# A change to a kernel

A Trainium2 kernel in raw Bass. Each change is traced through the code before it is run; then its result is given, and at the end why.

## The inputs

From the reference program:

~~~python
D_MODEL = 2048
BATCH = 1
SEQ = 256
DEPTH = 1
CTX_LEN = 256
GRID_W = 64
EPS = 1e-6
N_MOD = 6
CONV_DIM = 2048
CONV_WIDTH = 31
DN_HEADS = 16
DN_DK = 128
DN_DV = 128
DN_QK = DN_HEADS * DN_DK
DN_V = DN_HEADS * DN_DV
SHORT_CONV = 5
CHUNK = 64
PEER_HEADS = 8
PEER_KEYS = 128
PEER_EXPERTS = PEER_KEYS * PEER_KEYS
PEER_QDIM = 256
PEER_HALF = PEER_QDIM // 2
PEER_TOPK = 16
PEER_BLOCK = 128
COL_GLU = 2 * CONV_DIM
COL_QKV = 2 * DN_QK + DN_V
COL_Z = DN_V
COL_AB = 4 * DN_HEADS
COL_BR = 2 * D_MODEL
IN_COLS = COL_GLU + COL_QKV + COL_Z + COL_AB + COL_BR
BRANCH_WIDTH = 1024
N_BRANCH = 3
A_HEADS = 8
A_KEY = 128
A_VAL = BRANCH_WIDTH // A_HEADS
A_FDIM = A_HEADS * A_KEY
A_CHUNK = 64
B_HEADS = 8
B_HDIM = BRANCH_WIDTH // B_HEADS
B_CONV = 4
B_C = 8.0
C_HDIM = 64
C_HEADS = BRANCH_WIDTH // C_HDIM
C_GROUPS = 2
C_STATE = 128
C_CONV = 4
C_CHUNK = 128
C_CONV_DIM = BRANCH_WIDTH + 2 * C_GROUPS * C_STATE
IN_COLS_2 = sum(SPLITS)
_first_inputs = second_inputs
def setup_inputs(seed=0):
    out = dict(first_inputs(seed))
    for name, value in second_inputs(seed + 1).items():
        if name != "x":
            out[name + "_2"] = value
    return out
def setup_inputs(seed=0):
    import zlib
    import numpy as np
    out = dict(_drawn_inputs(seed))
    spreads = {}
    factors = {'conv_b': 3.73,
     'conv_ln_g': 2.973,
     'conv_ln_b': 5.666,
     'dn_norm_g': 3.004,
     'ssd_d_2': 28.961}
    for name, (base, spread) in spreads.items():
        noise = np.random.default_rng([zlib.crc32(name.encode()), seed]).standard_normal(out[name].shape)
        drawn = base * np.exp(spread * noise) if base else spread * noise
        out[name] = jnp.asarray(drawn.astype(out[name].dtype))
    for name, factor in factors.items():
        out[name] = (out[name] * factor).astype(out[name].dtype)
    return out
~~~

## The kernel

This version passes the check below. Parts that the changes do not touch are left out, as marked.

~~~python
import concourse.bass as bass
from concourse import mybir
from contextlib import ExitStack
P = 128
D = 2048
KT = D // P
L = 256
EPS = 1e-6
SLOTS = 4
HEADS = 16
SHORT = 5
WIDTH = 31
ROWW = 64
# ... lines 14 to 31 left out
def flat(ap):
    return ap.rearrange("p s c -> p (s c)")
class Core:
    def __init__(self, nc, ctx, inputs):
        self.nc, self.i = nc, inputs
        sb = lambda name, shape: ctx.enter_context(nc.sbuf_tensor(name, shape, F32))
        sem = lambda name: ctx.enter_context(nc.semaphore(name))
        at = -(-nc.sbuf_base // 32) * 32
        self.arena = sb("arena", [P, 200, L])
        self.rounded = [nc.alloc_sbuf_tensor_at(f"rounded{q}", [P, 4, L], F32R, offset=at + q * 4 * L * 4)
                        for q in range(50)]
# ... lines 43 to 45 left out
        self.ident, self.ones = self.cst[:, 0:P], self.cst[:, P:2 * P]
# ... lines 47 to 49 left out
        self.eps, self.neg_a = sb("eps", [P, 2]), sb("neg_a", [P, 1])
        self.gst = sb("gst", [P, 4, 2])[:]
        self.ps = [ctx.enter_context(nc.psum_tensor(f"bank{b}", [P, 512], F32)) for b in range(8)]
# ... lines 53 to 58 left out
        self.tile_done, self.tile_out = sem("tile_done"), sem("tile_out")
        self.tokens_in, self.taps_in, self.eps_set = sem("tokens_in"), sem("taps_in"), sem("eps_set")
        self.raw_loaded = [sem(f"weights_in_raw{r}") for r in range(2)]
        self.hi_done, self.lo_done, self.half_done = sem("weights_hi"), sem("weights_lo"), sem("half_multiplied")
        self.saved = sem("x_saved")
# ... lines 64 to 70 left out
    def sem(self, stage, name):
        if stage not in self.stage_sems:
            taken = self.stage_sems[stage] = []
            def finish():
                self.nc.clear_and_free_semaphores(taken)
                self.nc.all_engine_barrier()
            stage.callback(finish)
        self.stage_sems[stage].append(self.nc.alloc_semaphore(name))
        return self.stage_sems[stage][-1]
    def t(self, slot, n):
        return self.arena[:, slot:slot + n, :]
    def r(self, slot, n):
        return self.rounded[slot // 4][:, slot % 4:slot % 4 + n, :]
    def raw(self, r):
        return self.ring(r)
    def staged(self, part, b):
        return self.r(16 + 8 * b + 4 * part, 4).rearrange("p s c -> p (s c)")
# ... lines 88 to 91 left out
    def col(self, name):
        a, b = COL_AT[name]
        return self.cols[:, a:b]
# ... lines 95 to 104 left out
def linear(k, name, w, tiles, rhs, n, evac_on, evac, following=None, side=None, following3=None):
    nc = k.nc
    side = side or {}
    s0, e0 = k.seq, k.evacs
# ... lines 109 to 112 left out
        block = stage.enter_context(nc.Block())
# ... lines 114 to 160 left out
            def _(act):
                evacuate(act)
                if "scalar" in side:
                    side["scalar"](act)
            if "vector" in side:
                @block.vector
                def _(dve):
                    side["vector"](dve)
        else:
            @block.vector
            def _(dve):
                evacuate(dve)
            if "scalar" in side:
                @block.scalar
                def _(act):
                    side["scalar"](act)
        if "gpsimd" in side:
            @block.gpsimd
            def _(pool):
                side["gpsimd"](pool)
    k.seq += tiles
    k.evacs += tiles
def split(k, name, src, hi, lo, slots=KT, saves=0):
    with ExitStack() as stage:
        high, low = k.sem(stage, f"{name}_high"), k.sem(stage, f"{name}_low")
        block = stage.enter_context(k.nc.Block())
        @block.scalar
        def _(act):
            if saves:
                act.wait_ge(k.saved, 16 * saves)
            for q in range(0, slots, 4):
                act.activation(k.r(hi + q, 4), k.t(src + q, 4), ACT.Copy).then_inc(high, 1)
        @block.vector
        def _(dve):
            for q in range(0, slots, 4):
                dve.wait_ge(high, q // 4 + 1)
                dve.tensor_tensor(k.r(lo + q, 4), k.t(src + q, 4), k.r(hi + q, 4), ALU.subtract).then_inc(low, 1)
# ... lines 198 to 227 left out
        sem = k.raw_loaded[r] if following is None else k.slot_loaded[r]
        sp.dma_start(k.ring(r), src[r]).then_inc(sem, 16)
def linear3(k, name, w, tiles, hi, lo, evac_on, evac, following3=None, side=None, pairs=False, following=None):
    nc = k.nc
    side = side or {}
    s, e0 = k.raws, k.evacs
# ... lines 234 to 236 left out
        block = stage.enter_context(nc.Block())
        @block.sync
        def _(sp):
            if "sync" in side:
                side["sync"](sp)
            load_raw(k, sp, w, tiles, s)
            load_next(k, sp, following, following3, s + tiles)
# ... lines 244 to 281 left out
        def _(act):
            def make(g, r, first):
                for q in range(2):
                    make_high(k, act, g, r, q, s, first)
            engine(act, make, evac_on == "scalar")
        @block.vector
        def _(dve):
            def make(g, r, first):
                for q in range(2):
                    make_low(k, dve, g, r, q, s)
            engine(dve, make, evac_on == "vector")
# ... lines 293 to 300 left out
        sem = lambda n: k.sem(stage, n)
# ... lines 302 to 304 left out
        both = k.silu_c[:].rearrange("p (b t) -> p t b", b=2)
        block = stage.enter_context(nc.Block())
# ... lines 307 to 327 left out
        def _(pool):
            pool.memset(k.eps[:, 0:1], EPS).then_inc(k.eps_set, 1)
            pool.memset(k.eps[:, 1:2], P * EPS).then_inc(k.eps_set, 1)
        @block.scalar
        def _(act):
            act.wait_ge(k.eps_set, 2)
            act.wait_ge(cols_in, 32)
            act.activation(k.silu_c[:], k.cols[:, 0:32], ACT.Silu).then_inc(silu_done, 1)
            with act.Fori(0, NCH // 2) as pair:
                for a in range(2):
                    act.wait_ge(step, pair * 8 + 4 * (a + 1))
                    act.copy(rows_of(bass.ds(pair * 4 + 2 * a, 2)), k.ps[4 + a][0:2, 0:CH]).then_inc(kept, 1)
        @block.vector
        def _(dve):
            b0 = COL_AT["b_mod"][0]
            dve.wait_ge(turned, 1)
            for m, mod in enumerate((k.mod_x[:, 0:32], k.mod_c[:])):
                columns = k.ps[0][:, 0:64].rearrange("p (j m) -> p j m", m=2)[:, :, m]
                dve.tensor_tensor(mod, columns, k.cols[:, b0:b0 + 32], ALU.add).then_inc(out_done, 1)
            dve.wait_ge(out_done, 2)
            for gain, scale in ((k.gain1[:, 0:16], k.mod_x[:, 16:32]), (k.gain1[:, 16:32], k.mod_c[:, 16:32])):
                dve.scalar_tensor_tensor(out=gain, in0=scale, scalar=1.0, in1=k.col("norm1_g"), op0=ALU.add,
                                         op1=ALU.mult).then_inc(out_done, 1)
# ... lines 351 to 375 left out
def rms_norm(k, name, src, dst, tmp, n, parts, wait_tokens=False):
    nc = k.nc
    with ExitStack() as stage:
        sem = lambda s: k.sem(stage, f"{name}_{s}")
        squared, added, root, inverse, scaled, written = (sem(s) for s in (
            "squared", "added", "root", "inverse", "scaled", "written"))
        block = stage.enter_context(nc.Block())
# ... lines 383 to 399 left out
        def _(pe):
            for t in range(KT):
                pe.wait_ge(squared, t + 1)
                pe.matmul(k.ps[0][:, 0:n], k.ones[:], tmp(t % 2), start=(t == 0),
                          stop=(t == KT - 1)).then_inc(added, 1)
        @block.scalar
        def _(act):
            act.wait_ge(added, KT)
            act.activation(k.rstd[:, 0:n], k.ps[0][:, 0:n], ACT.Sqrt, bias=k.eps[:, 0:1],
                           scale=1.0 / D).then_inc(root, 1)
            for t in range(KT):
                act.wait_ge(scaled, t + 1)
                for a, b, gain, shift in parts:
                    bias = shift[:, t:t + 1] if shift is not None else 0.0
                    act.activation(dst(t, a), tmp(t % 2)[:, a:b], ACT.Identity, bias=bias,
                                   scale=gain[:, t:t + 1]).then_inc(written, 1)
# ... lines 416 to 419 left out
    first = 2 * D // CH * 4
    piece = lambda p: flat(k.t(160 + 8 * (p % 2), 8))
    sums = [flat(k.t(176 + 2 * a, 2)) for a in range(2)]
# ... lines 423 to 446 left out
        dst = k.t(144, 16).rearrange("p s (r w) -> p s r w", w=ROWW)
# ... lines 448 to 496 left out
def channel_norm(k, name, tile, tiles, per_sum, n, scale, bias, tmp0, before=None, after=None, beside=None):
    nc = k.nc
    tmp = lambda r: k.t(tmp0 + 2 * r, 2).rearrange("p s c -> p (s c)")[:, 0:n]
    sums = 4 // per_sum
    bank = (lambda r: k.ps[r]) if per_sum == 1 else (lambda r: k.ps[0])
    nafter = 2 if after is not None else 1
    with ExitStack() as stage:
        sem = lambda s: k.sem(stage, f"{name}_{s}")
        activated, squared, summed, root, inverse, scaled = (sem(s) for s in (
            "activated", "squared", "summed", "root", "inverse", "scaled"))
        block = stage.enter_context(nc.Block())
# ... lines 508 to 527 left out
        def _(pe):
            with pe.Fori(0, tiles // 4) as g:
                for r in range(4):
                    pe.wait_ge(squared, g * 4 + (r + 1))
                    mm = pe.matmul(bank(r)[:, 0:n], k.ones[:], tmp(r), start=(r % per_sum == 0),
                                   stop=(r % per_sum == per_sum - 1))
                    if r % per_sum == per_sum - 1:
                        mm.then_inc(summed, 1)
        @block.scalar
        def _(act):
            with act.Fori(0, tiles // 4) as g:
                if before is not None:
                    for r in range(4):
                        act.activation(tile(g * 4 + r), tile(g * 4 + r), before).then_inc(activated, 1)
                for r in range(sums):
                    act.wait_ge(summed, g * sums + (r + 1))
                    act.activation(tmp(r), bank(r * per_sum)[:, 0:n], ACT.Sqrt, bias=bias,
                                   scale=scale).then_inc(root, 1)
                if beside is not None:
                    beside(act, g)
# ... lines 548 to 570 left out
K_PAIRS = [tuple((80, 2, 16, 2 * p + b) for b in range(2)) for p in range(8)]
V_PAIRS = [tuple((112, 2, 32, 2 * p + b) for b in range(2)) for p in range(8)]
Q_PAIRS = [tuple((160, 1, 0, 2 * p + b) for b in range(2)) for p in range(8)]
K_FIRST = 6
def query_stage(k, w, hi, lo, w_next):
    nc = k.nc
    s, e0 = k.raws, k.evacs
    tiles = w.shape[0]
    halves = 2 * tiles
    x = lambda t: k.t(144 + t, 1)[:, 0, :]
    mean = k.t(196, 1)[:, 0, :]
    square = lambda t: k.t(197 + t % 2, 1)[:, 0, :]
    tmp = (192, 174)
    with ExitStack() as stage:
        sem = lambda n: k.sem(stage, f"query_{n}")
        summed, meaned, centred, squared, added, step, silued = (sem(n) for n in (
            "ln_summed", "ln_mean", "ln_centred", "ln_squared", "ln_added", "conv_step", "conv_kept"))
        block = stage.enter_context(nc.Block())
        @block.sync
        def _(sp):
            for j in range(2, tiles):
                sp.wait_ge(k.lo_done, 2 * (s + j - 2) + 2)
                sp.dma_start(k.raw(j % 2), w[j]).then_inc(k.raw_loaded[j % 2], 16)
            for r in range(2):
                sp.wait_ge(k.lo_done, 2 * (s + tiles - 2 + r) + 2)
                sp.dma_start(k.raw(r), w_next[r]).then_inc(k.plain_loaded[r], 16)
# ... lines 597 to 622 left out
            def high(j, q):
                if q == 0:
                    act.wait_ge(k.raw_loaded[j % 2], 16 * ((s + j) // 2) + 16)
                act.wait_ge(k.half_done, 2 * (s + j) + q - 1)
                act.activation(k.staged(0, q), k.raw(j % 2)[:, q * 1024:(q + 1) * 1024], ACT.Copy).then_inc(k.hi_done, 1)
# ... lines 628 to 659 left out
            def low(j, q):
                dve.wait_ge(k.hi_done, 2 * (s + j) + q + 1)
                dve.tensor_tensor(k.staged(1, q), k.raw(j % 2)[:, q * 1024:(q + 1) * 1024], k.staged(0, q),
                                  ALU.subtract).then_inc(k.lo_done, 1)
# ... lines 664 to 680 left out
    tiles = w.shape[0]
    x = lambda t: k.t(144 + t, 1)[:, 0, :]
    pairs = K_PAIRS[K_FIRST:] + Q_PAIRS + V_PAIRS
    tmp = (176, 178, 180, 182)
    square = lambda n: k.t(184 + 2 * (n % 4), 2)
# ... lines 686 to 693 left out
        sem = lambda n: k.sem(stage, f"conv_{n}")
# ... lines 695 to 698 left out
        sq_done, summed, root, inverse, norm_turned, norm_kept, norm_out, split_high, split_low = (sem(n) for n in (
            "squared", "summed", "norm_root", "norm_inverse", "norm_turned", "norm_kept", "norm_out", "split_high",
            "split_low"))
        scales_in = [sem(f"scales_in{b}") for b in range(2)]
        applied = sem("scales_applied")
        block = stage.enter_context(nc.Block())
# ... lines 705 to 756 left out
        def _(pool):
            pool.memset(sign[0:32, :], 1.0).then_inc(sign_set, 1)
            pool.memset(sign[32:64, :], -1.0).then_inc(sign_set, 1)
        @block.tensor
        def _(pe):
            def sums(first, last):
                for n in range(first, last):
                    pe.wait_ge(sq_done, n + 1)
                    wide = 4 if n < HEADS else 2
                    at = 4 * n if n < HEADS else 4 * HEADS + 2 * (n - HEADS)
                    sq = flat(square(n))
                    for c in range(wide):
                        mm = pe.matmul(k.ps[7][:, at + c:at + c + 1], sq[:, c * P:(c + 1) * P], k.ones[:, 0:1],
                                       start=True, stop=True)
                    mm.then_inc(summed, 1)
# ... lines 772 to 960 left out
CHUNKS = 4
# ... lines 962 to 969 left out
def delta_prepare(k, w, hi, lo, slot_of, following3, scratch):
    nc = k.nc
    s, e0 = k.raws, k.evacs
    tiles = w.shape[0]
# ... lines 974 to 991 left out
    halves = 2 * tiles
    with ExitStack() as stage:
        sem = lambda n: k.sem(stage, f"prep_{n}")
# ... lines 995 to 1000 left out
        block = stage.enter_context(nc.Block())
# ... lines 1002 to 1078 left out
        def _(act):
            def high(j, q):
                if q == 0:
                    act.wait_ge(k.raw_loaded[j % 2], 16 * ((s + j) // 2) + 16)
                act.wait_ge(k.half_done, 2 * (s + j) + q - 1)
                act.activation(k.staged(0, q), k.raw(j % 2)[:, q * 1024:(q + 1) * 1024], ACT.Copy).then_inc(k.hi_done, 1)
# ... lines 1085 to 1104 left out
            def differences(h, d):
# ... lines 1106 to 1108 left out
                for c in range(CHUNKS):
                    ins = act.activation(e[h % 2][:, d, c, :], grow[h % 2][:, d, c, :], ACT.Relu,
                                         bias=percol(k.gsum, h, c, d), scale=-1.0)
                if d == 1:
                    ins.then_inc(relu_done, 1)
            def decays(h, d):
                act.wait_ge(relu_done, h + 1)
                for c in range(CHUNKS):
                    ins = act.activation(e[h % 2][:, d, c, :], e[h % 2][:, d, c, :], ACT.Exp,
                                         bias=lnbeta(h, c, d), scale=-1.0)
# ... lines 1119 to 1139 left out
        def _(pool):
            def clear(n):
                pool.wait_ge(blk_in[n % 2], 64 * (n // 2 + 1))
                x = blk[n % 2]
                for half in (16, 8, 4, 2, 1):
                    pairs = 16 // half
                    rows, cols = (half, 0) if n % 2 == 0 else (0, half)
                    at = bass.AP(x.tensor, x.offset + rows * 32 + cols,
                                 [list(x.ap[0]), [66 * half, pairs], [32, half], [1, half]])
                    pool.memset(at, 0.0)
                diag = bass.AP(x.tensor, x.offset, [list(x.ap[0]), [33, 32]])
                pool.memset(diag, 1.0).then_inc(zeroed, 1)
            for n in range(4):
                clear(n)
        @block.vector
        def _(dve):
            def low(j, q):
                dve.wait_ge(k.hi_done, 2 * (s + j) + q + 1)
                dve.tensor_tensor(k.staged(1, q), k.raw(j % 2)[:, q * 1024:(q + 1) * 1024], k.staged(0, q),
                                  ALU.subtract).then_inc(k.lo_done, 1)
# ... lines 1160 to 1237 left out
def delta_scan(k, y_slot, gate_slot, z_slot, br_slot, scratch):
    nc = k.nc
    four = lambda ap: ap.rearrange("p (c t) -> p c t", t=P)
    both = lambda ap: ap.rearrange("p (d c t) -> p d c t", d=2, t=P)
# ... lines 1242 to 1261 left out
    bank = lambda b: four(k.ps[b][:])
    S, O = (0, 1), (2, 3)
# ... lines 1264 to 1266 left out
    col = lambda ap, h, d: ap.rearrange("p (c d h) -> p c d h", c=CHUNKS, d=2)[:, :, d, h:h + 1].broadcast_to([P, CHUNKS, P])
    percol = lambda ap, h, c, d: ap[:, 32 * c + 16 * d + h:32 * c + 16 * d + h + 1]
    def corners(level, d, transposed):
        low = (d == 0) == transposed
# ... lines 1271 to 1273 left out
    with ExitStack() as stage:
        sem = lambda n: k.sem(stage, f"dn_{n}")
# ... lines 1276 to 1280 left out
        tr_ready, ksc_done, kneg_done, vtok_done, w_ready, o_ready, o_kept, gate_done, gated = (sem(n) for n in (
# ... lines 1282 to 1288 left out
        block = stage.enter_context(nc.Block())
# ... lines 1290 to 1466 left out
        def _(act):
# ... lines 1468 to 1477 left out
            def gates(n):
                slot, func = ((gate_slot, ACT.Sigmoid), (z_slot, ACT.Silu), (br_slot, ACT.Sigmoid))[n // 4]
# ... lines 1480 to 1509 left out
        def _(pool):
            for x in (x5, x6):
                pool.memset(x.rearrange("p d c t -> p (d c t)"), 0.0).then_inc(zerox, 1)
        @block.vector
        def _(dve):
# ... lines 1515 to 1517 left out
            def scaled(h, dst, table, done):
# ... lines 1519 to 1584 left out
def elementwise(k, name, ops):
    with ExitStack() as stage:
        finished = k.sem(stage, f"{name}_finished")
        block = stage.enter_context(k.nc.Block())
        @block.vector
        def _(dve):
            for op in ops:
                op(dve).then_inc(finished, 1)
PEER_HEADS = 8
TOPK = 16
def expert_input(k, u, hi, lo, q_slot, key_slot, score_slot, w_slot, acts_dram, v):
    nc = k.nc
    s, e0 = k.raws, k.evacs
    tiles = u.shape[0]
# ... lines 1599 to 1601 left out
    row = lambda slot: k.t(slot, 1)[:, 0, :]
# ... lines 1603 to 1611 left out
    with ExitStack() as stage:
        sem = lambda n: k.sem(stage, f"peer_{n}")
# ... lines 1614 to 1616 left out
        block = stage.enter_context(nc.Block())
        @block.sync
        def _(sp):
# ... lines 1620 to 1623 left out
            def spill(t0, g, r, buffer):
                sp.wait_ge(k.tile_out, g * SLOTS + (e0 + t0 + r + 1))
                dst = acts_dram[t0 + r] if isinstance(g, int) else acts_dram[
# ... lines 1627 to 1652 left out
        def _(pe):
            def score(first):
                pe.wait_ge(k.keys_in, 32)
                for b in range(first, first + 4):
                    if first:
                        pe.wait_ge(copied, b - 3)
                    tt, hp = b // 4, b % 4
# ... lines 1660 to 1665 left out
            def half(t0, g, r, q, first):
# ... lines 1667 to 1670 left out
                for m in range(8):
                    wh, wl = (k.staged(p, q)[:, m * P:(m + 1) * P] for p in range(2))
# ... lines 1673 to 1716 left out
        def _(act):
            def high(t0, g, r, q):
                if q == 0:
                    act.wait_ge(k.raw_loaded[r % 2], g * 32 + (16 * ((s + t0 + r) // 2) + 16))
                act.wait_ge(k.half_done, g * (2 * SLOTS) + (2 * (s + t0 + r) + q - 1))
                act.activation(k.staged(0, q), k.raw(r % 2)[:, q * 1024:(q + 1) * 1024], ACT.Copy).then_inc(k.hi_done, 1)
# ... lines 1723 to 1784 left out
        def _(dve):
            def low(t0, g, r, q):
                dve.wait_ge(k.hi_done, g * (2 * SLOTS) + (2 * (s + t0 + r) + q + 1))
                dve.tensor_tensor(k.staged(1, q), k.raw(r % 2)[:, q * 1024:(q + 1) * 1024], k.staged(0, q),
                                  ALU.subtract).then_inc(k.lo_done, 1)
# ... lines 1790 to 1908 left out
def expert_output(k, v, act_slot, acts_dram, x_slot, gate, x_saved, following3):
    nc = k.nc
    s = k.raws
    tiles = v.shape[0]
# ... lines 1913 to 1916 left out
    with ExitStack() as stage:
        added, weighted, a_high, a_low, x_in, kept, kept2, turned = (k.sem(stage, f"expert_{n}") for n in (
            "added", "acts_weighted", "acts_high", "acts_low", "x_in", "tokens0_kept", "tokens1_kept", "turned"))
        ytok = lambda tt: flat(k.t(act_slot + 8 * tt, 8))
        block = stage.enter_context(nc.Block())
# ... lines 1922 to 2020 left out
        block = stage.enter_context(k.nc.Block())
        @block.sync
        def _(sp):
            sp.dma_start(dram, k.t(slot, KT)).then_inc(k.saved, 16)
def dt_product(k, h_slot):
    H = 16
    with ExitStack() as stage:
        w_in, dt_ready, kept = (k.sem(stage, f"dt_{n}") for n in ("weights_in", "ready", "kept"))
        block = stage.enter_context(k.nc.Block())
        wdt = flat(k.t(80, 1))
        @block.sync
        def _(sp):
            sp.dma_start(wdt, k.i["w_dt"]).then_inc(w_in, 16)
        @block.tensor
        def _(pe):
            pe.wait_ge(w_in, 16)
            for kt in range(KT):
                mm = pe.matmul(k.ps[0][0:H, 0:L], wdt[:, kt * H:(kt + 1) * H], k.t(h_slot + kt, 1)[:, 0, :],
                               start=(kt == 0), stop=(kt == KT - 1))
            mm.then_inc(dt_ready, 1)
        @block.scalar
        def _(act):
            act.wait_ge(dt_ready, 1)
            act.copy(k.dt_raw[0:H, :], k.ps[0][0:H, 0:L]).then_inc(kept, 1)
F_AT, BX_AT, Q_AT, I_AT, XBC_AT, ZA_AT, BZ_AT, CZ_AT = 64, 72, 80, 88, 96, 108, 116, 124
GATE_AT = (64, 160, 132)
OUT_HI, OUT_LO = (88, 148, 104), (80, 180, 96)
BEFORE_GATES = 68
PLAIN_GATES = 28
def mixers(k, w, hi, lo, following3):
    nc = k.nc
    s, e0 = k.raws, k.evacs
    tiles = w.shape[0]
    halves = 2 * tiles
    H, G, SH, W = 8, 2, 16, 4
    wide = lambda slot, c: flat(k.t(slot + 4 * c, 4))
    tile = lambda slot, j: k.t(slot + j, 1)[:, 0, :]
    fs, t1s, keys, sums = F_AT, 148, 132, 140
# ... lines 2059 to 2091 left out
    with ExitStack() as stage:
        sem = lambda n: k.sem(stage, f"mix_{n}")
# ... lines 2094 to 2097 left out
        rgw_in, lam_a, lam_v, rg_conv, gated, sig, rg_a, rg_x, rg_r, rg_th, rg_root, rg_u, rg_h, rg_out = (sem(n) for n in (
            "rg_weights_in", "lam_act", "lam_dve", "rg_conv", "rg_gates_ready", "rg_sigmoids", "rg_act", "rg_x", "rg_r",
            "rg_th", "rg_root", "rg_u", "rg_h", "rg_out"))
        masks_in, turned, vtok_done, diff_done, e_done, qk_done, scored, masked, summed, off_ready, off_done, o_ready, o_done = (
            sem(n) for n in ("masks_in", "turned", "vtok_done", "diff_done", "e_done", "qk_done", "scored", "masked",
                             "summed", "off_ready", "off_done", "o_ready", "o_done"))
        z_silu, x_silu, ssd_conv, xs_turned, xdt_done, cb_ready, cb_done, row_ready, row_diff, row_exp, lm_done, y_ready, y_done = (
# ... lines 2105 to 2110 left out
        block = stage.enter_context(nc.Block())
# ... lines 2112 to 2114 left out
        def _(sp):
            for j in range(2, tiles):
                if j == 6:
                    sp.dma_start(wa, k.i["rg_wa"]).then_inc(rgw_in, 16)
                    sp.dma_start(wx, k.i["rg_wx"]).then_inc(rgw_in, 16)
                if j == 14:
                    sp.wait_ge(dt_v, 3)
                    sp.dma_start(incl, k.i["cst"][:, 256 + 14 * P:256 + 15 * P]).then_inc(incl_in, 16)
                if j == 36:
                    sp.wait_ge(rg_h, 8)
                    sp.dma_start(flat(k.t(188, 4))[:, 0:7 * P], k.i["cst"][:, 256:256 + 7 * P]).then_inc(masks_in, 16)
                sp.wait_ge(k.lo_done, 2 * (s + j - 2) + 2)
                sp.dma_start(k.raw(j % 2), w[j]).then_inc(k.raw_loaded[j % 2], 16)
            load_next(k, sp, None, following3, s + tiles)
        @block.gpsimd
        def _(pool):
            pool.memset(one, 1.0).then_inc(ones_set, 1)
            for i in range(28):
                pool.wait_ge(masked, 4 + i + 1)
                if i >= 4:
                    pool.wait_ge(summed, i - 3)
                pool.tensor_tensor(diag[:, i % 4, :], diag[:, i % 4, :], tmp[i % 2], ALU.add).then_inc(summed, 1)
        @block.tensor
        def _(pe):
# ... lines 2139 to 2163 left out
            def v_turn():
                have(pe, 31)
                pe.wait_ge(sig, 16)
                for b in range(4):
                    for m in range(4):
                        tt, h = (4 * b + m) // H, (4 * b + m) % H
# ... lines 2170 to 2205 left out
            def x_turn():
                pe.wait_ge(x_silu, 2)
                pe.wait_ge(o_done, 8)
                for b in range(4):
                    tt, g = b // 2, b % 2
# ... lines 2211 to 2257 left out
            for i in range(halves):
# ... lines 2259 to 2263 left out
                for m in range(8):
                    wh, wl = (k.staged(p, half)[:, m * P:(m + 1) * P] for p in range(2))
# ... lines 2266 to 2305 left out
        def _(act):
            def high(j, half):
                if half == 0:
                    act.wait_ge(k.raw_loaded[j % 2], 16 * ((s + j) // 2) + 16)
                act.wait_ge(k.half_done, 2 * (s + j) + half - 1)
                act.activation(k.staged(0, half), k.raw(j % 2)[:, half * 1024:(half + 1) * 1024], ACT.Copy).then_inc(k.hi_done, 1)
# ... lines 2312 to 2342 left out
            def sigmoids(p, b):
# ... lines 2344 to 2347 left out
                for m, (dst, bias) in enumerate(((rs, "ba"), (igs, "bx"))):
                    act.activation(tile(dst, h), k.ps[4 + 2 * (p % 2) + b][:, m * L:(m + 1) * L], ACT.Sigmoid,
                                   bias=k.col(bias)[:, h:h + 1]).then_inc(sig, 1)
# ... lines 2351 to 2396 left out
            def c_squares(first):
                act.wait_ge(c_gated, 2)
                for j in range(first, first + 2):
                    act.activation(csq(j), oc(j), ACT.Square).then_inc(csquared, 1)
            def c_sqrt():
                for g in range(G):
                    act.wait_ge(csummed, g + 1)
                    act.activation(crs(g), k.ps[4 + g][:, 0:L], ACT.Sqrt, bias=k.eps[:, 0:1], scale=1.0 / 512).then_inc(croot, 1)
            def high_part(b, c, done, need):
                act.wait_ge(done, need)
                act.activation(k.r(OUT_HI[b] + 4 * c, 4), k.t(OUT_LO[b] + 4 * c, 4), ACT.Copy).then_inc(split_high, 1)
# ... lines 2408 to 2411 left out
            act.activation(nega, k.col("ssd_alog")[0:SH, :], ACT.Exp).then_inc(dt_a, 1)
# ... lines 2413 to 2469 left out
        def _(dve):
            def low(j, half):
                dve.wait_ge(k.hi_done, 2 * (s + j) + half + 1)
                dve.tensor_tensor(k.staged(1, half), k.raw(j % 2)[:, half * 1024:(half + 1) * 1024], k.staged(0, half),
                                  ALU.subtract).then_inc(k.lo_done, 1)
            def conv(src_slot, dst_slot, first, count, of, taps, bias, step, base):
                for n in range(W):
                    for b in range(count):
                        j = first + b
                        src, dst = tile(src_slot, j), tile(dst_slot, j)
# ... lines 2480 to 2498 left out
            def decay(c, step):
                f, t1, ky = wide(fs, c), wide(t1s, c), wide(keys, c)
                if step == 0:
                    dve.wait_ge(dec_a, 3 * c + 3)
                    dve.scalar_tensor_tensor(out=t1, in0=f, scalar=0.0, in1=t1, op0=ALU.min, op1=ALU.subtract).then_inc(dec_v, 1)
                elif step == 1:
                    dve.wait_ge(dec_v, 2 * c + 1)
                    dve.tensor_tensor(ky, t1, f, ALU.subtract).then_inc(dec_v, 1)
            def scans(c, m):
                dve.wait_ge(ones_set, 1)
                for h in range(4 * c + 2 * m, 4 * c + 2 * m + 2):
                    dve.tensor_tensor_scan(tile(sums, h), one, tile(t1s, h), 0.0, ALU.mult, ALU.add).then_inc(scanned, 1)
            def lam_small():
                dve.wait_ge(lam_a, 3)
                dve.tensor_scalar(s2, k.col("lam"), -1.0, 0.0, ALU.mult, ALU.max).then_inc(lam_v, 1)
                dve.wait_ge(lam_v, 1)
                dve.tensor_tensor(s1, s1, s2, ALU.add).then_inc(lam_v, 1)
# ... lines 2516 to 2518 left out
            def dt_small():
                dve.wait_ge(dt_a, 4)
                dve.scalar_tensor_tensor(out=dt, in0=dt, scalar=0.0, in1=dtmp, op0=ALU.max, op1=ALU.add).then_inc(dt_v, 1)
# ... lines 2522 to 2527 left out
            def rg_plus(c):
                dve.wait_ge(rg_a, 4 * c + 4)
                dve.wait_ge(rg_x, c + 1)
                dve.tensor_scalar(wide(xr, c), wide(ths, c), 1.0, None, ALU.add).then_inc(rg_r, 1)
            def rg_inverse(h):
                dve.wait_ge(rg_r, 2)
                dve.reciprocal(tile(xr, h), tile(xr, h)).then_inc(rg_r, 1)
# ... lines 2535 to 2540 left out
            def rg_scan(first):
                dve.wait_ge(rg_a, 16)
                for h in range(first, first + 2):
                    dve.wait_ge(rg_u, h // 4 + 1)
                    dve.tensor_tensor_scan(tile(ths, h), tile(as_, h), tile(igs, h), 0.0, ALU.mult, ALU.add).then_inc(rg_h, 1)
            halved = lambda ap, w_: ap.rearrange("p (n b w) -> p n b w", b=2, w=w_)
            def level(l, c, step):
# ... lines 2548 to 2550 left out
                if step == 0:
# ... lines 2552 to 2555 left out
                    dve.tensor_tensor(right(es), right(sums), mid, ALU.subtract).then_inc(diff_done, 1)
# ... lines 2557 to 2562 left out
            def mask(n, c):
                for b in (2 * c, 2 * c + 1):
# ... lines 2565 to 2569 left out
                    if i >= 2:
                        dve.wait_ge(summed, i - 1)
# ... lines 2572 to 2574 left out
            def xdts(first):
                for b in range(first, first + 2):
                    tt, g = b // 2, b % 2
# ... lines 2578 to 2581 left out
            def cbms(g):
                dve.wait_ge(cb_ready, 1)
                src, dst = k.ps[4 + g], cbm[:, g, :]
                dve.tensor_tensor(dst[:, 0:P], src[:, 0:P], incl, ALU.mult)
                dve.tensor_copy(dst[:, P:L], src[:, P:L])
                dve.tensor_tensor(dst[:, L:384], src[:, L:384], incl, ALU.mult).then_inc(cb_done, 1)
            def row_diffs(h):
                dve.wait_ge(row_ready, h + 1)
# ... lines 2590 to 2592 left out
                dve.tensor_scalar(lm[h % 2][:, L:384], k.ps[4 + h % 2][:, P:L], ccol[:, 1, h:h + 1], 0.0,
                                  ALU.subtract, ALU.min).then_inc(row_diff, 1)
# ... lines 2595 to 2597 left out
            def y_kept(h):
                at = slice(64 * (h % 2), 64 * (h % 2) + 64)
                dve.wait_ge(y_ready, h + 1)
                dve.scalar_tensor_tensor(out=oc(h // 2)[at, :], in0=xs(h // 2)[at, :], scalar=k.col("ssd_d")[at, h // 2:h // 2 + 1],
                                         in1=k.ps[6 + h % 2][at, 0:L], op0=ALU.mult, op1=ALU.add).then_inc(y_done, 1)
# ... lines 2603 to 2610 left out
            def h_inverse(h):
                dve.wait_ge(hroot, h // 2 + 1)
                at = hrs(h // 2)[:, L * (h % 2):L * (h % 2) + L]
                dve.reciprocal(at, at).then_inc(hinverse, 1)
# ... lines 2615 to 2622 left out
            def c_inverse(g):
                dve.wait_ge(croot, g + 1)
                dve.reciprocal(crs(g), crs(g)).then_inc(cinverse, 1)
# ... lines 2626 to 2629 left out
            def low_part(b, c, need):
                dve.wait_ge(split_high, need)
                x = k.t(OUT_LO[b] + 4 * c, 4)
                dve.tensor_tensor(k.r(OUT_LO[b] + 4 * c, 4), x, k.r(OUT_HI[b] + 4 * c, 4), ALU.subtract).then_inc(split_low, 1)
            rg, sc = rg_conv_(), ssd_conv_()
            for i in range(halves):
                low(i // 2, i % 2)
                if i == 9:
                    dve.tensor_scalar(dt, k.dt_raw[0:SH, :], k.col("ssd_dtb")[0:SH, :], None, ALU.add).then_inc(dt_v, 1)
# ... lines 2639 to 2700 left out
                if 193 <= i < 196:
                    for h in range(3 * (i - 193), min(8, 3 * (i - 192))):
                        h_gate(h)
                if i in (196, 197):
                    c_inverse(i - 196)
                if 198 <= i < 201:
                    for j in range(3 * (i - 198), min(8, 3 * (i - 197))):
                        c_scale(j)
                if i in (201, 202):
                    low_part(1, i - 201, i - 200)
                if i in (203, 204):
                    low_part(0, i - 203, i - 200)
                if i in (206, 207):
# ... lines 2714 to 2719 stand in the diff
        i = inputs
        def one(slot, count):
            return lambda j: k.t(slot, count)[:, bass.ds(j, 1), :].rearrange("p s c -> p (s c)")
        def fixed(slot):
            return lambda kt: k.t(slot + kt, 1)[:, 0, :]
        def rounded(slot):
            return lambda kt: k.r(slot + kt, 1)[:, 0, :]
        x1_saved = nc.dram_tensor("x1_saved", (P, KT, L), F32).ap()
        x2_saved = nc.dram_tensor("x2_saved", (P, KT, L), F32).ap()
        acts_saved = nc.dram_tensor("acts_saved", (P, P, L), F32).ap()
        scratch = {n: nc.dram_tensor(f"delta_{n}", shape, F32).ap() for n, shape in (
            ("v", (P, 32, L)), ("y", (P, KT, L)), ("g", (P, P)), ("norm", (96, P)), ("m", (HEADS * HEAD_GAP,)), ("aq", (HEADS, P, 1024)),
            ("inv", (2 * HEADS * 32 * 1024,)))}
        def keep(slot, count, func=ACT.Copy):
            def evac(act, j, ps):
                return act.activation(one(slot, count)(j), ps, func)
# ... lines 2736 to 2738 left out
        rms_norm(k, "norm1", lambda t: k.x_ctx(slice(0, 2 * L))[:, t, :],
# ... lines 2740 to 2747 left out
        linear3(k, "gate", w_in[0:16], 16, rounded(160), rounded(176), "scalar", keep(64, 16, ACT.Sigmoid),
                w_in[16:18], side={"sync": load_taps})
        linear3(k, "glu", w_in[16:32], 16, rounded(160), rounded(176), "vector",
                lambda dve, j, ps: dve.tensor_tensor(one(64, 16)(j), ps, one(64, 16)(j), ALU.mult),
                following=w_in[32:36])
        linear(k, "kv", w_in[32:64], 32, k.hx, 2 * L, "scalar",
               lambda act, j, ps: act.copy(k.t(80, 64)[:, bass.ds(j * 2, 2), :].rearrange("p s c -> p (s c)"), ps),
               side=grid_conv_side(k), following3=w_in[64:66])
# ... lines 2756 to 2762 left out
        channel_norm(k, "onorm", o, 16, 1, L, 1.0 / P, k.eps[:, 0:1], 48,
                     after=lambda dve, j: dve.scalar_tensor_tensor(
                         out=o(j), in0=o(j), scalar=k.col("dn_g"), in1=z(j), op0=ALU.mult, op1=ALU.mult))
        def load_x(sp):
            sp.dma_start(k.t(32, 16), i["x"]).then_inc(k.tokens_in, 16)
        split(k, "split_o", 160, 176, 160)
        linear3(k, "dn_out", i["w_dn_out"], 16, rounded(176), rounded(160), "vector",
               lambda dve, j, ps: dve.tensor_tensor(br(j), ps, br(j), ALU.mult), i["w_out"], side={"sync": load_x})
        elementwise(k, "merge", [lambda dve, q=q: dve.tensor_tensor(k.t(64 + 4 * q, 4), k.t(64 + 4 * q, 4),
                                                                    k.t(144 + 4 * q, 4), ALU.add) for q in range(4)])
        x1 = one(32, 16)
        def add_mixer(dve, j, ps):
            dve.wait_ge(k.tokens_in, 48)
            return dve.scalar_tensor_tensor(out=x1(j), in0=ps, scalar=k.mod_x[:, bass.ds(j + 32, 1)], in1=x1(j),
                                            op0=ALU.mult, op1=ALU.add)
        split(k, "split_y", 64, 80, 64)
        linear3(k, "w_out", i["w_out"], 16, rounded(80), rounded(64), "vector", add_mixer, i["peer_w_q"])
        save(k, 32, x1_saved)
        rms_norm(k, "norm2", fixed(32), lambda t, a: fixed(48)(t), lambda b: k.t(80 + b, 1)[:, 0, :], L,
                 [(0, L, k.gain2, k.mod_x[:, 48:64])])
        u, v = i["peer_u"], i["peer_v"]
        def load_keys(sp):
            sp.dma_start(flat(k.t(80, 8)), i["peer_keys"]).then_inc(k.keys_in, 16)
            sp.dma_start(k.iota, i["cst"][:, 256 + 16 * P:256 + 17 * P]).then_inc(k.keys_in, 16)
        split(k, "split_t", 48, 32, 48, saves=1)
        linear3(k, "peer_q", i["peer_w_q"], 16, rounded(32), rounded(48), "scalar", keep(64, 16), u[0:2],
                side={"sync": load_keys})
        expert_input(k, u, rounded(32), rounded(48), 64, 80, 176, 64, acts_saved, v)
        w2 = i["w_in_2"]
        expert_output(k, v, 64, acts_saved, 32, k.mod_x[:, 80:96], x1_saved, w2[0:2])
        rms_norm(k, "final1", fixed(32), lambda t, a: fixed(32)(t), lambda b: k.t(80 + b, 1)[:, 0, :], L,
                 [(0, L, k.col("final_g"), None)])
        rms_norm(k, "norm_2", fixed(32), lambda t, a: fixed(48)(t), lambda b: k.t(80 + b, 1)[:, 0, :], L,
                 [(0, L, k.col("norm_w"), None)])
        save(k, 32, x2_saved)
        dt_product(k, 48)
# ... lines 2799 to 2829 stand in the diff
    n = w.shape[1] // P
    return np.ascontiguousarray(w.reshape(kt, P, n, P).transpose(2, 1, 0, 3)).reshape(n, P, kt * P)
def _channels(x):
    import numpy as np
    x = np.asarray(x)
    return np.ascontiguousarray(x.T.reshape(-1, P, x.shape[0]).transpose(1, 0, 2))
def _cols(v):
    import numpy as np
    v = np.asarray(v).reshape(-1)
    if v.size % P:
        v = np.concatenate([v, np.zeros(P - v.size % P, v.dtype)])
    return v.reshape(-1, P).T
def _constants():
# ... lines 2843 to 2847 left out
def layouts(v):
# ... lines 2849 to 2854 left out
    cols = {
# ... lines 2856 to 2860 left out
        "ssd_cb": a["ssd_conv_b_2"], "ssd_g": a["ssd_norm_w_2"], "final_w": a["final_norm_w_2"],
# ... lines 2862 to 2910 left out
~~~

## The check

Each version is built for the chip and then run in the instruction-level simulator with its race detector on. The run must end, and the outputs must be finite and agree with the reference within bounds. A version can fail by a data race, a semaphore race, a deadlock, NaN or inf, wrong values, a read of memory that it has not written, or a refusal by the build. The simulator fills memory that was never written with NaN and refuses most reads of bytes that still belong to an earlier tile. The race detector takes semaphore waits and drains, with what follows from them, as order. Queue order serves between TensorE's matmuls and transposes, except in the row-tile case below; on another engine it does not order a compute instruction's write after an earlier compute instruction's read, whatever the distance. It also counts as data races, when nothing orders them, two engines on one PSUM bank and 32-partition quadrant, reads included; two matmuls from different row tiles of one tiling mode into one bank and quadrant; and two Pool instructions in which different Q7 cores both read or both write the same 16 partitions, the cores being counted from each operand's start partition. A wait on an engine's compute instruction covers its earlier compute instructions. Most reads of SBUF or PSUM bytes last written under another tensor's name are refused, padding included.

## Change 1, to the kernel above

~~~diff
--- before.py
+++ after.py
@@ -2714,6 +2714,132 @@
                     low_part(2, i - 206, i - 201)
     k.raws += tiles
     k.evacs += tiles
+def branch_outputs(k, w, x_slot, x_saved, gain, out):
+    nc = k.nc
+    s, e0 = k.raws, k.evacs
+    tiles = 24
+    halves = 2 * tiles
+    tile = lambda slot, j: k.t(slot + j, 1)[:, 0, :]
+    x = lambda m: tile(x_slot, m)
+    gate = lambda b, m: tile(GATE_AT[b], m)
+    SQ = 48
+    inverse = k.gst[:, 0, :]
+    with ExitStack() as stage:
+        sem = lambda n: k.sem(stage, f"final_{n}")
+        x_in, first, second, third, added, squared, prescaled, summed, root, inverted, row_ready, scaled, stored = (sem(n) for n in (
+            "x_in", "gated0", "gated1", "gated2", "added", "squared", "prescaled", "summed", "root", "inverted", "row_ready",
+            "scaled", "stored"))
+        gated = (first, second, third)
+        block = stage.enter_context(nc.Block())
+        @block.sync
+        def _(sp):
+            for j in range(2, tiles):
+                sp.wait_ge(k.lo_done, 2 * (s + j - 2) + 2)
+                sp.dma_start(k.raw(j % 2), w[j]).then_inc(k.raw_loaded[j % 2], 16)
+                if j == 2:
+                    sp.dma_start(k.t(x_slot, KT), x_saved).then_inc(x_in, 16)
+            for c in range(4):
+                sp.wait_ge(scaled, c + 1)
+                sp.dma_start(out[:, 4 * c:4 * c + 4], k.t(x_slot + 4 * c, 4)).then_inc(stored, 16)
+            sp.wait_ge(stored, 64)
+        @block.tensor
+        def _(pe):
+            def sums(m):
+                pe.wait_ge(squared, m + 1)
+                for tt in range(2):
+                    mm = pe.matmul(k.ps[4 + tt][:, 0:1], tile(SQ, m % 4)[:, tt * P:(tt + 1) * P], k.ones[:, 0:1],
+                                   start=(m == 0), stop=(m == KT - 1))
+                mm.then_inc(summed, 1)
+            for i in range(halves):
+                j, q = i // 2, i % 2
+                b = j // 8
+                if q == 0 and j >= 4:
+                    pe.wait_ge(k.tile_out, e0 + j - 3)
+                pe.wait_ge(k.lo_done, 2 * (s + j) + q + 1)
+                dst = k.ps[j % 4][:, q * L:(q + 1) * L]
+                for m in range(8):
+                    wh, wl = (k.staged(p, q)[:, m * P:(m + 1) * P] for p in range(2))
+                    hi, lo = k.r(OUT_HI[b] + m, 1)[:, 0, :], k.r(OUT_LO[b] + m, 1)[:, 0, :]
+                    pe.matmul(dst, wh, hi, start=(m == 0), stop=False)
+                    pe.matmul(dst, wh, lo, start=False, stop=False)
+                    mm = pe.matmul(dst, wl, hi, start=False, stop=(m == 7))
+                mm.then_inc(k.half_done, 1)
+                if i >= 36:
+                    sums(i - 36)
+            for m in range(12, KT):
+                sums(m)
+            pe.wait_ge(inverted, 1)
+            for tt in range(2):
+                mm = pe.matmul(k.ps[6][:, tt * P:(tt + 1) * P], inverse[:, tt:tt + 1].broadcast_to([P, P]), k.ident[:],
+                               start=True, stop=True)
+            mm.then_inc(row_ready, 1)
+        @block.scalar
+        def _(act):
+            def high(j, q):
+                if q == 0:
+                    act.wait_ge(k.raw_loaded[j % 2], 16 * ((s + j) // 2) + 16)
+                act.wait_ge(k.half_done, 2 * (s + j) + q - 1)
+                act.activation(k.staged(0, q), k.raw(j % 2)[:, q * 1024:(q + 1) * 1024], ACT.Copy).then_inc(k.hi_done, 1)
+            def square(m):
+                act.wait_ge(added, 2 * KT + m + 1)
+                if m >= 4:
+                    act.wait_ge(summed, m - 3)
+                act.activation(tile(SQ, m % 4), x(m), ACT.Square).then_inc(squared, 1)
+            def prescale(m):
+                act.wait_ge(squared, m + 1)
+                act.activation(x(m), x(m), ACT.Identity, scale=gain[:, m:m + 1]).then_inc(prescaled, 1)
+            for i in range(halves):
+                high(i // 2, i % 2)
+                if i >= 35:
+                    square(i - 35)
+                    prescale(i - 35)
+            for m in range(13, KT):
+                square(m)
+            for tt in range(2):
+                act.wait_ge(summed, KT)
+                act.activation(inverse[:, tt:tt + 1], k.ps[4 + tt][:, 0:1], ACT.Sqrt, bias=k.eps[:, 0:1],
+                               scale=1.0 / D).then_inc(root, 1)
+            for m in range(13, KT):
+                prescale(m)
+        @block.vector
+        def _(dve):
+            def low(j, q):
+                dve.wait_ge(k.hi_done, 2 * (s + j) + q + 1)
+                dve.tensor_tensor(k.staged(1, q), k.raw(j % 2)[:, q * 1024:(q + 1) * 1024], k.staged(0, q),
+                                  ALU.subtract).then_inc(k.lo_done, 1)
+            def multiply(i):
+                b, m = i // KT, i % KT
+                dve.wait_ge(k.half_done, 2 * s + i + 1)
+                dve.tensor_tensor(gate(b, m), k.ps[(i // 2) % 4][:, (i % 2) * L:(i % 2) * L + L], gate(b, m),
+                                  ALU.mult).then_inc(gated[b], 1)
+                if i % 2:
+                    dve.nop().then_inc(k.tile_out, 1)
+            def add(b, m):
+                if b == 0 and m == 0:
+                    dve.wait_ge(x_in, 16)
+                dve.wait_ge(gated[b], m + 1)
+                if b > 0:
+                    dve.wait_ge(added, (b - 1) * KT + m + 1)
+                dve.tensor_tensor(x(m), x(m), gate(b, m), ALU.add).then_inc(added, 1)
+            for i in range(halves + 2):
+                if i < halves:
+                    low(i // 2, i % 2)
+                if i >= 2:
+                    if i - 2 >= KT:
+                        if i - 2 < 2 * KT:
+                            add(0, i - 2 - KT)
+                        else:
+                            add(1, i - 2 - 2 * KT)
+                    multiply(i - 2)
+                    if i - 2 >= 2 * KT:
+                        add(2, i - 2 - 2 * KT)
+            dve.wait_ge(root, 2)
+            dve.reciprocal(inverse, inverse).then_inc(inverted, 1)
+            dve.wait_ge(row_ready, 1)
+            row = k.ps[6][:, 0:L].unsqueeze(1).broadcast_to([P, 4, L])
+            for c in range(4):
+                dve.wait_ge(prescaled, 4 * c + 4)
+                dve.tensor_tensor(k.t(x_slot + 4 * c, 4), k.t(x_slot + 4 * c, 4), row, ALU.mult).then_inc(scaled, 1)
 def program(nc, inputs, out):
     with ExitStack() as ctx:
         k = Core(nc, ctx, inputs)
@@ -2799,31 +2925,7 @@
         split(k, "split_h3", 48, 32, 48, saves=2)
         wo2 = i["w_out_2"]
         mixers(k, w2, rounded(32), rounded(48), wo2[0:2])
-        def load_x2(sp):
-            sp.dma_start(k.t(32, 16), x2_saved).then_inc(k.tokens_in, 16)
-        for b in range(3):
-            gate = lambda j, b=b: flat(k.t(GATE_AT[b], 16)[:, bass.ds(j * 2, 2), :])
-            linear3(k, f"out{b}", wo2[8 * b:8 * b + 8], 8, rounded(OUT_HI[b]), rounded(OUT_LO[b]), "vector",
-                    lambda dve, j, ps, gate=gate: dve.tensor_tensor(gate(j), ps, gate(j), ALU.mult),
-                    wo2[8 * b + 8:8 * b + 10] if b < 2 else None, pairs=True,
-                    side={"sync": load_x2} if b == 0 else None)
-        with ExitStack() as stage:
-            block = stage.enter_context(nc.Block())
-            @block.vector
-            def _(dve):
-                dve.wait_ge(k.tokens_in, 64)
-        for b in range(3):
-            elementwise(k, f"add{b}", [lambda dve, q=q, b=b: dve.tensor_tensor(
-                k.t(32 + 4 * q, 4), k.t(32 + 4 * q, 4), k.t(GATE_AT[b] + 4 * q, 4), ALU.add) for q in range(4)])
-        rms_norm(k, "final2", fixed(32), lambda t, a: fixed(32)(t), lambda b: k.t(64 + b, 1)[:, 0, :], L,
-                 [(0, L, k.col("final_w"), None)])
-        with ExitStack() as stage:
-            stored = k.sem(stage, "stored")
-            block = stage.enter_context(nc.Block())
-            @block.sync
-            def _(sp):
-                sp.dma_start(out, k.t(32, 16)).then_inc(stored, 16)
-                sp.wait_ge(stored, 16)
+        branch_outputs(k, wo2, 32, x2_saved, k.col("final_w"), out)
 def _weights(w, kt=KT):
     import numpy as np
     w = np.asarray(w)
~~~

### Trace

1. The diff, hunk by hunk.
   - Hunk 1 adds `branch_outputs`.
     - Sync: the `raw` ring, `x_saved` into slots 32-47, four stores to `out`.
     - TensorE: banks `k.ps[0..3]` for 24 tiles in halves of 256 columns, column 0 of banks 4 and 5 for square sums, bank 6 for the turned row.
     - ScalarE: `high`, `square` into slots 48-51, `prescale` in place on x, two `Sqrt` into `gst[:, 0, :]`.
     - VectorE: `low`, `multiply`, `add`, a `nop` on `tile_out`, `reciprocal`, the final scaling.
     - New semaphores: `x_in`, `gated0..2`, `added`, `squared`, `prescaled`, `summed`, `root`, `inverted`, `row_ready`, `scaled`, `stored`.
   - Hunk 2 removes three `linear3` calls with `pairs=True`, the `tokens_in` 64 wait, the elementwise adds, `rms_norm` "final2" and the store, and calls the new function.

2. Sync and slots. `k.t(x_slot, KT)` is slots 32-47 and `SQ` is 48-51. `staged` covers 16-31. The gates are 64-79, 160-175 and 132-147. `OUT_HI` is 88-95, 148-155, 104-111; `OUT_LO` is 80-87, 180-187, 96-103. None overlaps 32-51. x is written by DMA through `arena` and read through `k.t`, the same name. `hi` and `lo` were written through `k.r` by `high_part` and `low_part` and are read through `k.r`. The save of `x2_saved` was awaited by `split(..., saves=2)`. This place closes.

3. Weight pipeline base counts. `high(0,0)` waits for `half_done` 2s-1, `high(0,1)` for 2s, and index 2 (`high(1,0)`) for 2s+1, which is half 0 done. So staged buffer 0 is reused only after half 0. The ring reload for j waits for `lo_done` 2(s+j-2)+2, both lows of tile j-2. At j=23 that is 2s+44, which DVE reaches with index 43. Consistent.

4. PSUM banks 0-3, first trip. TensorE writes `dst = k.ps[j % 4][:, q * L:(q + 1) * L]`. Half 0 goes to bank 0 columns 0-255; half 1 goes to bank 0 columns 256-511. The second group's `start` clears written-bits over the whole bank, but half 0's group has ended and its data stays. The values are safe in that respect.

5. Can VectorE read bank 0 while TensorE writes it? `multiply(0)` waits `dve.wait_ge(k.half_done, 2 * s + i + 1)`, which is 2s+1: half 0 only. It reads columns 0-255 of bank 0.
   - TensorE's half 1 waits for `lo_done` 2s+2, raised by `low(0,1)` in DVE trip 1. `multiply(0)` comes in trip 2, so half 1 need not wait for it.
   - In the other direction, trip 2 first runs `low(1,0)`, which waits for `hi_done` 2s+3. That `high` waits for `half_done` 2s+1 and not 2s+2. So nothing on the DVE side requires half 1 to be finished.
   - The `tile_out` wait applies only from j=4.
   - Half 1 is 24 matmuls following half 0 directly, so the read can fall among them.
   - The Trainium skill's PSUM page says that a TensorE write and a VectorE read of one bank and quadrant collide even at disjoint columns. All four quadrants are common here.

   Finding: an unordered bank conflict between `multiply(0)` and half 1.

6. Middle and last trips of the same access. `multiply(20)` waits for 2s+21 and reads bank 2 (tile 10), while half 21 writes bank 2 under `lo_done` 2s+22 from an earlier trip. `multiply(46)` reads bank 3 against half 47. Every even i repeats the pattern. For odd i the next half goes to another bank, so only the bank's reuse four tiles later matters.

7. Bank reuse. `pe.wait_ge(k.tile_out, e0 + j - 3)` at j=4 wants tile 0 evacuated. The increment is on `dve.nop()`. The PSUM page calls a trailing nop's increment no completion signal, since the sequencer waits only for dispatch. Whether the detector counts it as covering the earlier `multiply` is not settled by the printed lines.

8. The adds. `add(0, m)` runs in trips 18-33 and takes `added` to 16. From trip 34 each trip runs `add(1, m)`, `multiply(32+m)`, `add(2, m)`. The wait in `add(2,1)` is `added` 18, already reached by `add(2,0)`, which looks one short of `add(1,1)` at 19. However `add(2,1)` also waits `gated[2]` 2, raised by `multiply(33)`, which follows `add(1,1)` on the same queue, and a wait on a compute instruction covers its engine's earlier compute instructions. That read is ordered.

9. The squares. `square(m)` waits `act.wait_ge(added, 2 * KT + m + 1)`. With the interleaving, `added` is 18 after trip 34 and 20 after trip 35; it passes 33 at `add(1,8)` in trip 42.
   - ScalarE reaches `square(0)` at i=35 after `high(35)` and waits for 33.
   - VectorE in trip 36 runs `low(18,0)`, which waits for `high` index 36, queued behind `square(0)`.
   - `added` therefore stops at 20.

   ScalarE waits for VectorE and VectorE for ScalarE on every schedule: a hang, if the run gets that far.

10. Square sums. Banks 4 and 5 each hold one group over m=0..15, with `start` only at m=0 and no other matmul in those banks between. Each `tile(SQ, m % 4)[:, tt*P:...]` gives 128 tokens on the output partitions. `square(m)` for m of 4 or more waits for `summed` m-3, freeing its ring slot. In the tail, TensorE runs `sums(12)` to `sums(15)`, matching 16 squares. Values and counts fit.

11. Tail. `Sqrt` waits for `summed` 16; `reciprocal` waits for `root` 2; TensorE waits for `inverted`. The stationary operand `inverse[:, tt:tt+1].broadcast_to([P, P])` against `ident` gives inverse[n] on every partition, as needed. `prescale(m)` waits for `squared` m+1, so its in-place write follows the square's read. The final multiply waits for `prescaled` 4c+4 and `row_ready`. Each store waits for `scaled` c+1. The operands fit their engines: the matmuls write PSUM, VectorE has one PSUM input, and the DMA touches only SBUF and DRAM.

12. Weighing. Two faults stand. The bank conflict of step 5 is met at the first two halves, with no chain of semaphores ordering it, and a detector that counts waits as order sees it on every schedule. The cycle of step 9 is also certain, but is reached only at half 35, far later in the run. The forecast is a data race on bank 0 between `multiply(0)` and the matmuls of half 1, with a hang as what would follow were the race not reported first.

Verdict before the run: it fails with a data race (chance of passing: 2 in 100).

### Result

The version failed with a data race.

~~~text
PsumBankConflict: PSUM bank conflict (core 0): DVE READ(bank0) and the earlier PE WRITE(bank0) both use PSUM bank 0, partitions 0-31, and nothing orders them: the earlier instruction is PE instruction #25043 and engine DVE is only synchronized with PE instructions through #25019.
Prior Instruction I-31223 :  PE Matmult out=[dt.float32@bank0_set+256:[[512, 128], [1, 256]]] in=[dt.float32r@rounded23_72_set+768:[[1024, 128], [1, 256]], dt.float32r@rounded7_56_set+896:[[1024, 128], [1, 128]]] start_tensor_calc=False stop_tensor_calc=True tile_size=(128, 128) tile_position=(0, 0)  update:S[half_multiplied]++1
Current Instruction I-32656 : DVE TensorTensor wait:S[half_multiplied]>=1033 out=[dt.float32@arena_set+16384:[[51200, 128], [1, 256]]] in=[dt.float32@bank0_set:[[512, 128], [1, 256]], dt.float32@arena_set+16384:[[51200, 128], [1, 256]]] op=AluOpType.mult  update:S[final_gated0]++1
~~~

## Trying a fix

Step 5 found it: final_gated0's multiply(0) waits only for half_done 1033, while PE #25043, half 1's closing matmul, writes bank0_set+256. Even multiplies must wait for both halves. Steps 7 to 9 name the nop release, add(2,1)'s count and square's cycle; all are mended.

~~~diff
--- before.py
+++ after.py
@@ -2755,5 +2755,5 @@
                 b = j // 8
                 if q == 0 and j >= 4:
-                    pe.wait_ge(k.tile_out, e0 + j - 3)
+                    pe.wait_ge(gated[(j - 4) // 8], 2 * ((j - 4) % 8) + 2)
                 pe.wait_ge(k.lo_done, 2 * (s + j) + q + 1)
                 dst = k.ps[j % 4][:, q * L:(q + 1) * L]
@@ -2782,5 +2782,5 @@
                 act.activation(k.staged(0, q), k.raw(j % 2)[:, q * 1024:(q + 1) * 1024], ACT.Copy).then_inc(k.hi_done, 1)
             def square(m):
-                act.wait_ge(added, 2 * KT + m + 1)
+                act.wait_ge(added, KT + 2 * m + 2)
                 if m >= 4:
                     act.wait_ge(summed, m - 3)
@@ -2810,9 +2810,7 @@
             def multiply(i):
                 b, m = i // KT, i % KT
-                dve.wait_ge(k.half_done, 2 * s + i + 1)
+                dve.wait_ge(k.half_done, 2 * s + i + 2 - i % 2)
                 dve.tensor_tensor(gate(b, m), k.ps[(i // 2) % 4][:, (i % 2) * L:(i % 2) * L + L], gate(b, m),
                                   ALU.mult).then_inc(gated[b], 1)
-                if i % 2:
-                    dve.nop().then_inc(k.tile_out, 1)
             def add(b, m):
                 if b == 0 and m == 0:
@@ -2820,5 +2818,5 @@
                 dve.wait_ge(gated[b], m + 1)
                 if b > 0:
-                    dve.wait_ge(added, (b - 1) * KT + m + 1)
+                    dve.wait_ge(added, (b - 1) * KT + b * m + 1)
                 dve.tensor_tensor(x(m), x(m), gate(b, m), ALU.add).then_inc(added, 1)
             for i in range(halves + 2):
~~~

Each multiply now follows both halves of its bank, and a bank returns to TensorE through the increments of the multiplies themselves. low(i+1) precedes multiply(i), so the longer wait closes no cycle. add(2,m) raises added to KT+2m+2 in trip 34+m, before ScalarE's trip 35+m needs it. The tail, never reached so far, is the remaining risk: its bounds, names and normalisation. A pass is likely. Chance of passing: 87 in 100.

The patched version passed the check.

The run confirms that the last patch cures the conflict and that the tail holds; it was not run on a chip. It gives up the overlap of an even multiply with its bank's second half. Giving consecutive halves different banks in the `dst` line, with matching reads and reuse waits, would keep it. "all are mended" overstates: step 8 found that `add(2,1)` "is ordered". The `gated` and `added` edits were not tested alone.

## Why change 1 failed

The rule comes from the check and the PSUM page: two engines on one bank and quadrant conflict, even at disjoint columns, unless waits or drains order them. Before the change, the `pairs=True` calls of `linear3` likely evacuated only finished tiles; their waits are left out.

A run on a chip would go wrong when the two accesses overlap in time: the PSUM page reports `PSUM_COLLISION` and wrong data.

The trace in hindsight. The forecast before the first run was right; step 5 decided it. Step 9's hang is a second fault by the code's counts, though no run showed it: the old `square(0)` wants `added` 33, while VectorE stops at 20. The patched version asks for `KT + 2 * m + 2`, so `square(0)` wants 18, reached in trip 34, which needs only `high` 34. Step 7's doubt about `dve.nop()` is not settled by the result: the patched version drops that nop and waits on the multiplies' own `gated` increments.

To carry over. When an evacuation is split into finer pieces, check that the matmuls issued after the awaited piece write another PSUM bank or other quadrants, or order them by a wait, either before the evacuation or after it; disjoint columns of one bank do not keep two engines apart.
